# Three-block network with attention, recurrence and seven-product MLPs

A Trainium2 kernel in Tile, and a series of changes to it. Each change is traced through the code, then its result is given.

The kernel runs three blocks over 1024 tokens. For the dense products each fp32 operand is split into a high and a low float32r part, and `mm3` forms each product from three matmuls that accumulate in PSUM. The MLPs of blocks 2 and 3 use a seven-product block scheme: `mlp_up` writes combinations of the hidden blocks to the DRAM tile `hd`, and `mlp_down` walks 28 steps, seven names in `OPS` times four values of `c`. Each step loads weights with `fetch`, loads and splits operands in `prepare`, multiplies in `product`, and at `c == 3` `evacuate` folds four PSUM banks into `u2`, `c11`, `c22` and `u3`, whose finished slices go to `done`. Large tiles share the eight buffers of tag `slot`, smaller ones the pools `wk`, `wp` and `pw`, and the framework's tracked reads and writes order the engines.

## The inputs

The reference program's inputs, by name, type and shape:

~~~text
x: float32 [1, 1024, 1024]
meta_tokens: float32 [16, 1024]
norm_g: float32 [1, 1024]
w_in: float32 [1, 1024, 9216]
conv_w: float32 [1, 31, 1024]
conv_b: float32 [1, 1024]
ln_g: float32 [1, 1024]
ln_b: float32 [1, 1024]
w_conv_out: float32 [1, 1024, 1024]
lb_logits: float32 [2, 1024]
gnorm_g: float32 [1, 1024]
w_rec_out: float32 [1, 1024, 1024]
w_out: float32 [1, 1024, 1024]
final_g: float32 [1024]
mix_norm_g_2: float32 [1, 1024]
w_in_2: float32 [1, 1024, 2816]
rel_bias_2: float32 [1, 8, 257]
conv_w_2: float32 [1, 3, 256]
sg_ln_g_2: float32 [1, 256]
sg_ln_b_2: float32 [1, 256]
sg_w_2: float32 [1, 4, 128, 128]
sg_b_2: float32 [1, 4, 128]
group_norm_g_2: float32 [1, 1024]
w_out_2: float32 [1, 1024, 1024]
mlp_norm_g_2: float32 [1, 1024]
w_up_2: float32 [1, 1024, 4096]
w_down_2: float32 [1, 4096, 1024]
final_norm_g_2: float32 [1024]
w_in_3: float32 [1, 1024, 2568]
b_gate_3: float32 [1, 8]
w_conv_3: float32 [1, 4, 1024]
hn_g_3: float32 [1, 512]
w_pool_3: float32 [1, 4, 128, 128]
pool_scale_3: float32 [1, 512]
w_out_3: float32 [1, 1024, 1024]
ln1_g_3: float32 [1, 1024]
ln1_b_3: float32 [1, 1024]
w_ff1_3: float32 [1, 1024, 4096]
w_ff2_3: float32 [1, 4096, 1024]
ln2_g_3: float32 [1, 1024]
ln2_b_3: float32 [1, 1024]
~~~

## The kernel

This version passes the check below. Parts that the changes do not touch are left out, as marked.

~~~python
from contextlib import ExitStack
import numpy as np
import concourse.bass as bass
from concourse import mybir
F32 = mybir.dt.float32
F32R = mybir.dt.float32r
I32 = mybir.dt.int32
AF = mybir.ActivationFunctionType
ALU = mybir.AluOpType
AX = mybir.AxisListType
PSUM = bass.MemoryType.PSUM
DRAM = bass.MemoryType.DRAM
T = 1024
NM = 16
TM = T + NM
KT = 8
OPS = ("P1", "P2", "P5", "P6", "P7", "P4", "P3")
HALF = 512
XA = NM + HALF
SLOT = 4 * (14 + TM)
WN = 8 * 264
WSPLIT = 4
ALPHA = 2.0 ** 0.25
T2 = ((0, HALF), (HALF, HALF))
NEG = -1e30
VEC_SIZES = (
# ... lines 27 to 31 left out
VECS = {}
NV = 0
# ... lines 34 to 36 left out
class Body:
    def __init__(self, ctx, tc, ins, out):
# ... lines 39 to 41 left out
        self.const = e(tc.tile_pool(name="const", bufs=1))
        self.wp = e(tc.tile_pool(name="wp", bufs=2))
        self.hs = e(tc.tile_pool(name="hs", bufs=8))
        self.dr = e(tc.tile_pool(name="dr", bufs=1, space=DRAM))
        self.psd = e(tc.tile_pool(name="psd", bufs=4, space=PSUM))
        self.pss = e(tc.tile_pool(name="pss", bufs=4, space=PSUM))
        self.wk = e(tc.tile_pool(name="wk", bufs=2))
        nc = self.nc
        c = self.const
        self.vecs = c.tile([128, NV], F32, name="vecs")
        nc.sync.dma_start(out=self.vecs, in_=self.i["vecs"])
        self.ones = c.tile([128, 128], F32, name="ones")
        nc.vector.memset(self.ones, 1.0)
        self.eps6 = c.tile([128, 1], F32, name="eps6")
        nc.vector.memset(self.eps6, 1e-6)
        self.eps5 = c.tile([128, 1], F32, name="eps5")
        nc.vector.memset(self.eps5, 1e-5)
        self.one1 = c.tile([128, 1], F32, name="one1")
        nc.vector.memset(self.one1, 1.0)
    def phase(self, name, bufs=2):
        self.end_phase()
        self.ph = ExitStack()
        self.pw = self.ph.enter_context(self.tc.tile_pool(name="pw" + name, bufs=bufs))
        return self.pw
    def end_phase(self):
        if getattr(self, "ph", None) is not None:
            self.ph.close()
        self.ph = None
    def hp(self):
        return self.tc.high_priority(3000)
    def vec(self, name, j=None, n=1):
        o, k = VECS[name]
        if j is None:
            return self.vecs[:, o:o + k]
        return self.vecs[:, o + j:o + j + n]
    def slot(self, shape, dt=F32, name="slot"):
        return self.hs.tile(shape, dt, tag="slot", name=name)
    def halves(self, name, dt=F32):
        return [self.slot([128, KT, HALF], dt, name=f"{name}{j}") for j in range(2)]
    def weights(self, aps):
        self.wq = list(aps)
        self.wready = []
        self.wnext()
    def wnext(self):
        if not self.wq:
            return
        ap = self.wq.pop(0)
        nc = self.nc
        n = ap.shape[-1]
        with self.tc.high_priority(400):
            raw = self.wp.tile([128, WN], F32, tag="wraw", name="wraw", bufs=1)[:, :n]
            nc.sync.dma_start(out=raw, in_=ap)
            hi = self.wp.tile([128, WN], F32R, tag="whi", name="whi")[:, :n]
            lo = self.wp.tile([128, WN], F32R, tag="wlo", name="wlo")[:, :n]
            for o in range(0, n, n // WSPLIT):
                c = slice(o, o + n // WSPLIT)
                self.split(raw[:, c], hi[:, c], lo[:, c])
        self.wready.append((hi, lo))
    def wget(self, ahead=True):
        if not self.wready:
            self.wnext()
        r = self.wready.pop(0)
        if ahead:
            self.wnext()
        return r
    def split(self, src, hi, lo):
        self.nc.scalar.copy(out=hi, in_=src)
        self.nc.vector.tensor_tensor(out=lo, in0=src, in1=hi.bitcast(F32), op=ALU.subtract)
    def mm3(self, ps, w, x, first, last):
        mm = self.nc.tensor.matmul
        mm(ps, w[0], x[0], start=first, stop=False)
        mm(ps, w[0], x[1], start=False, stop=False)
        mm(ps, w[1], x[0], start=False, stop=last)
    def psum_d(self):
        return self.psd.tile([128, 512], F32, tag="d", name="psd")
    def psum_s(self):
        return self.pss.tile([128, 512], F32, tag="s", name="pss")
    def dense(self, w, f, x, t0=0, n=HALF, kt=KT, ks=None):
        ps = self.psum_d()[:, :n]
        v = [a.rearrange("p (f k c) -> p f k c", k=kt, c=128) for a in w]
        ks = list(ks or range(kt))
        for k in ks:
            y = x(k) if callable(x) else [a[:, k] for a in x]
            self.mm3(ps, [a[:, f, k] for a in v], [a[:, t0:t0 + n] for a in y], k == ks[0], k == ks[-1])
        return ps
    def dense_tok(self, w, x, t0, n=128):
        nf = w[0].shape[-1] // 8
        ps = self.psum_d()[:n, :nf]
        if nf == 256:
            v = [a.rearrange("p (f k c) -> p k f c", k=KT, c=128) for a in w]
        else:
            v = [a.rearrange("p (k c) -> p k c", k=KT) for a in w]
        for k in range(KT):
            self.mm3(ps, [a[:, k, t0:t0 + n] for a in x], [a[:, k] for a in v], k == 0, k == KT - 1)
        return ps
    def colsum(self, src, lhsT=None):
        ps = self.psum_s()[:, :src.shape[-1]]
        self.nc.tensor.matmul(ps, self.ones if lhsT is None else lhsT, src, start=True, stop=True)
        return ps
    def rstd(self, dst, src, scale, eps):
        self.nc.scalar.activation(out=dst, in_=src, func=AF.Sqrt, scale=scale, bias=eps[:dst.shape[0]])
        self.nc.vector.reciprocal(out=dst, in_=dst)
        return dst
    def t(self, tag="t", n=512, dt=F32):
        return self.wk.tile([128, XA], dt, tag=tag, name=tag, bufs=1 if tag == "acc" else 2)[:, :n]
    def p(self, tag, n=TM, **kw):
        return self.pw.tile([128, n], F32, tag=tag, name=tag, **kw)
    def squares(self, c, scale=None):
        V, S = self.nc.vector, self.nc.scalar
        acc = None
        for k in range(KT):
            sq = self.t("acc" if k == 0 else "t")
            kw = {} if scale is None else {"scale": scale[:, k:k + 1]}
            S.activation(out=sq, in_=c(k) if callable(c) else c[:, k], func=AF.Square, **kw)
            if k:
                V.tensor_tensor(out=acc, in0=acc, in1=sq, op=ALU.add)
            else:
                acc = sq
        return acc
    def columns(self, acc):
        n = acc.shape[-1] // 128
        ps = self.psum_s()[:, 0:n]
        for i in range(n):
            self.nc.tensor.matmul(ps[:, i:i + 1], acc[:, 128 * i:128 * i + 128], self.ones[:, 0:1], start=True, stop=True)
        return ps
    def row(self, col):
        n = col.shape[-1]
        ps = self.psum_s()[:, :128 * n]
        for i in range(n):
            self.nc.tensor.matmul(ps[:, 128 * i:128 * i + 128], col[:, i:i + 1].to_broadcast([128, 128]), self.ident,
                                  start=True, stop=True)
        return ps
    def head_wide(self, col):
        wide = self.t("r")
        self.nc.scalar.copy(out=wide.rearrange("p (m c) -> p m c", c=64), in_=col.unsqueeze(2).to_broadcast([128, 8, 64]))
        return wide
    def head_rows(self, wide):
        ps = self.psum_s()
        for m in range(4):
            c = slice(128 * m, 128 * m + 128)
            self.nc.tensor.matmul(ps[:, c], wide[:, c], self.ident, start=True, stop=True)
        return ps
    def col(self):
        return self.wk.tile([128, 4], F32, tag="col", name="col", bufs=8)
    def split_scaled(self, src, scale, hi, lo):
        self.nc.scalar.activation(out=hi, in_=src, func=AF.Copy, scale=scale)
        self.nc.vector.scalar_tensor_tensor(out=lo, in0=src, scalar=scale, in1=hi.bitcast(F32), op0=ALU.mult, op1=ALU.subtract)
    def layernorm_T(self, c, eps, tag="t"):
        V, S = self.nc.vector, self.nc.scalar
        acc = self.t("acc")
        V.tensor_tensor(out=acc, in0=c(0), in1=c(1), op=ALU.add)
        for k in range(2, KT):
            V.tensor_tensor(out=acc, in0=acc, in1=c(k), op=ALU.add)
        mu = self.col()
        S.activation(out=mu, in_=self.columns(acc), func=AF.Copy, scale=1.0 / 1024)
        mu = self.row(mu)
        acc = self.t("acc")
        for k in range(KT):
            V.tensor_tensor(out=c(k), in0=c(k), in1=mu, op=ALU.subtract)
            sq = acc if k == 0 else self.t(tag)
            S.activation(out=sq, in_=c(k), func=AF.Square)
            if k:
                V.tensor_tensor(out=acc, in0=acc, in1=sq, op=ALU.add)
        r = self.row(self.rstd(self.col(), self.columns(acc), 1.0 / 1024, eps))
        for k in range(KT):
            V.tensor_tensor(out=c(k), in0=c(k), in1=r, op=ALU.mult)
    def split_halves(self, src, name, shape=None):
        Y = []
        for hf in range(2):
            y = [self.slot([128, KT, HALF], F32R, name=f"{name}{hf}{j}") for j in range(2)]
            for k in range(KT):
                self.split(src(hf, k), y[0][:, k], y[1][:, k])
            Y.append(y)
        return Y
    def order(self):
        i = self.i
        W = i["w_in"]
        ga, gb, gz, gq, gf, gi, gr, gmc, gmr = range(9)
        o = []
        for p in range(4):
# ... lines 222 to 228 left out
        W = i["w_in_2"]
# ... lines 230 to 236 left out
    def run(self):
        nc = self.nc
        self.weights(self.order())
        self.ident = self.const.tile([128, 128], F32, name="ident")
        nc.sync.dma_start(out=self.ident, in_=self.i["ident"])
        H = self.block1()
        self.block3(*self.block2(H))
        self.end_phase()
    def out_proj(self, Y, w_name, ks, res, alpha, post, start=None, each=None):
        V = self.nc.vector
# ... lines 247 to 274 left out
    def mlp_up(self, B, H, up, late=None):
        nc = self.nc
        V, S, PE = nc.vector, nc.scalar, nc.tensor
        self.phase("m", 4)
        hd = self.dr.tile([128, 4, 7, 4, HALF], F32, name="hd")
        def activate(dst, src=None):
            S.activation(out=dst, in_=dst if src is None else src, func=AF.Relu)
            S.activation(out=dst, in_=dst, func=AF.Square)
            return dst
        def store(p, name, src):
            nc.gpsimd.dma_start(out=hd[:, p // 4, OPS.index(name), p % 4], in_=src)
        def sums(p, b11, b12, b21, b22):
            t2, t3, t4 = (self.p("v", HALF) for _ in range(3))
            V.tensor_tensor(out=t3, in0=b22, in1=b12, op=ALU.subtract)
            V.tensor_tensor(out=b12, in0=b12, in1=b11, op=ALU.subtract)
            V.tensor_tensor(out=t2, in0=b22, in1=b12, op=ALU.subtract)
            V.tensor_tensor(out=t4, in0=b21, in1=t2, op=ALU.subtract)
            for name, x in (("P7", t3), ("P5", b12), ("P6", t2), ("P4", t4)):
                store(p, name, x)
        ws = [self.wget(), self.wget(False)]
        hid = {}
        for hf in range(2):
            if hf:
                (b11, b21), (b12, b22) = ([h[:, 4 * kh:4 * kh + 4] for kh in range(2)] for h in H)
                TT = [self.slot([128, 2, 4, HALF], F32R, name=f"T{j}") for j in range(1, 3)]
# ... lines 300 to 327 left out
        NS = 14
# ... lines 329 to 331 left out
        def load(n):
            if n < NS:
                raw = self.wp.tile([128, WN], F32, tag="wraw", name="wraw", bufs=1)[:, :2048]
                nc.sync.dma_start(out=raw, in_=self.i[up][2 + n])
                st[n]["A"] = {(f + 1, k + 1): raw[:, 1024 * f + 512 * k:1024 * f + 512 * k + 512] for f in range(2) for k in range(2)}
        def prepare(i):
            n, name = seq[i]
            z = st[n]
            if i % 2 == 0:
                tag = ("whi", "wlo")[i // 2 % 2]
                ring.append(self.wp.tile([128, WN], F32R, tag=tag, name=tag)[:, :2048].rearrange("p (o x c) -> p o x c", o=2, x=2))
            op = z[name] = ring[-1][:, i % 2]
            A = z["A"]
            def combine(key, x, y, o, dst=None):
                z[key] = self.p("s", HALF) if dst is None else dst
                V.tensor_tensor(out=z[key], in0=x, in1=y, op=o)
            if name == "P5":
                combine("S", A[2, 1], A[2, 2], ALU.add)
            elif name == "P6":
                combine("S", z["S"], A[1, 1], ALU.subtract, z["S"])
            elif name == "P7":
                combine("S3", A[1, 1], A[2, 1], ALU.subtract)
            elif name == "P3":
                combine("S4", A[1, 2], z["S"], ALU.subtract)
            src = {"P1": A[1, 1], "P2": A[1, 2], "P3": z.get("S4"), "P4": A[2, 2], "P5": z.get("S"), "P6": z.get("S"),
                   "P7": z.get("S3")}[name]
            self.split(src, op[:, 0], op[:, 1])
            if name == "P3":
                load(n + 1)
        def product(i):
            n, name = seq[i]
            z = st[n]
            ps = z["ps"] = self.psum_s() if i % 2 else self.psum_d()
            w, x = z[name], moving[name]
            for k in range(4):
                c = slice(128 * k, 128 * k + 128)
                self.mm3(ps, [w[:, y, c] for y in range(2)], [x[:, y, k] for y in range(2)], k == 0, k == 3)
            def add(dst, src, ps=ps):
                V.tensor_tensor(out=dst, in0=ps, in1=src, op=ALU.add)
                return dst
            with self.hp():
                if name == "P1":
                    z["P1s"] = self.t("r")
                    S.copy(out=z["P1s"], in_=ps)
                elif name == "P2":
                    z["B11"] = activate(add(self.t("t"), z["P1s"]))
                    store(n + 2, "P1", z["B11"])
                elif name == "P5":
                    z["P5s"] = ps
                elif name == "P6":
                    z["U2"] = add(self.t("xr"), z["P1s"])
                elif name == "P7":
                    z["U3"] = add(self.t("acc"), z["U2"])
                    add(z["U2"], z["U2"], z["P5s"])
                    z["B22"] = activate(add(self.t("r"), z["U3"], z["P5s"]))
                    store(n + 2, "P3", z["B22"])
                elif name == "P4":
                    z["B21"] = activate(add(z["U3"], z["U3"]))
                    store(n + 2, "P2", z["B21"])
                elif name == "P3":
                    z["B12"] = activate(add(z["U2"], z["U2"]))
            if name == "P3":
                sums(n + 2, z["B11"], z["B12"], z["B21"], z["B22"])
        AHEAD = 6
        load(0)
# ... lines 397 to 400 left out
            if i >= 0:
                product(i)
        return hd
    def mlp_down(self, hd, res, alpha, down, done, tokens=False, step=None):
        nc = self.nc
        V, S = nc.vector, nc.scalar
        H, saved = [], []
        seq = [(name, c) for name in OPS for c in range(4)]
        blocks = {"P1": (0,), "P2": (1,), "P5": (2, 3), "P6": (0,), "P7": (0, 2), "P4": (3,), "P3": (1,)}
        A, ops, banks = {}, {}, {}
        def fetch(i):
            name, c = seq[i]
            A[i] = self.slot([128, 2, 4 * HALF], name="A")
            for j, x in enumerate(blocks[name]):
                nc.sync.dma_start(out=A[i][:, j], in_=down[c, x])
        def prepare(i):
            name, c = seq[i]
            raw = [self.p("s" if i % 2 or not i else "v", HALF) for _ in range(4)]
            for k in range(4):
                nc.gpsimd.dma_start(out=raw[k], in_=hd[:, c, OPS.index(name), k])
            x = self.slot([128, 2, 4, HALF], F32R, name="Bx")
            w = [self.wp.tile([128, WN], F32R, tag=tag, name=tag)[:, :4 * HALF] for tag in ("whi", "wlo")]
            t = A.pop(i)
            if name == "P5" and c % 2 == 0:
                saved.append(self.slot([128, 2, 4 * HALF], name="S"))
            s = saved[c // 2][:, c % 2] if saved else None
            dst, a, b, o = {"P5": (s, t[:, 0], t[:, 1], ALU.add), "P6": (s, s, t[:, 0], ALU.subtract),
                            "P7": (t[:, 0], t[:, 0], t[:, 1], ALU.subtract), "P3": (t[:, 0], t[:, 0], s, ALU.subtract),
                            }.get(name, (t[:, 0], None, None, None))
            for k in range(4):
                u = slice(HALF * k, HALF * k + HALF)
                if a is not None:
                    V.tensor_tensor(out=dst[:, u], in0=a[:, u], in1=b[:, u], op=o)
                self.split(dst[:, u], w[0][:, u], w[1][:, u])
                self.split(raw[k], x[:, 0, k], x[:, 1, k])
            ops[i] = w, x
        def add(dst, x, y):
            V.tensor_tensor(out=dst, in0=x, in1=y, op=ALU.add)
        def residual(dst, src, hf, fh, m):
            i, j = (hf, fh) if tokens else (fh, hf)
            xr = self.t("xr")
            nc.gpsimd.dma_start(out=xr, in_=res[:, 4 * i + m, HALF * j:HALF * j + HALF])
            V.scalar_tensor_tensor(out=dst, in0=xr, scalar=alpha, in1=src, op0=ALU.mult, op1=ALU.add)
        def evacuate(name, m, ps):
            u2, c11, c22, u3 = H
            if name == "P1":
                S.copy(out=u2[:, m], in_=ps)
                residual(c11[:, m], ps, 0, 0, m)
            elif name == "P2":
                add(c11[:, m], ps, c11[:, m])
            elif name == "P5":
                S.copy(out=c22[:, m], in_=ps)
            elif name == "P6":
                add(u2[:, m], ps, u2[:, m])
            elif name == "P7":
                add(u3[:, m], ps, u2[:, m])
            elif name == "P4":
                add(u3[:, m], ps, u3[:, m])
            elif name == "P3":
                add(u2[:, m], ps, u2[:, m])
                done(1, 0, m, u2[:, m])
        def product(i):
            name, c = seq[i]
            w, x = ops.pop(i)
            if c == 0:
                banks[name] = [(self.psum_s if OPS.index(name) % 2 else self.psum_d)() for _ in range(4)]
            if (name, c) == ("P1", 2):
                for j in range(2):
                    t = self.slot([128, 2, 4, HALF], name=f"sum{j}")
                    H.extend((t[:, 0], t[:, 1]))
            if name == "P4":
                u2, _, c22, u3 = (h[:, c] for h in H)
                add(u2, u2, c22)
                add(c22, c22, u3)
                residual(u3, u3, 0, 1, c)
                residual(c22, c22, 1, 1, c)
                residual(u2, u2, 1, 0, c)
                done(1, 1, c, c22)
            elif name in ("P5", "P3"):
                done(0, int(name == "P3"), c, H[1 if name == "P5" else 3][:, c])
            if step is not None:
                step(name, c)
            for m in range(4):
                ps = banks[name][m]
                for k in range(4):
                    if tokens:
                        a = [x[:, y, k, 128 * m:128 * m + 128] for y in range(2)]
                        b = [y[:, HALF * k:HALF * k + HALF] for y in w]
                    else:
                        a = [y[:, HALF * k + 128 * m:HALF * k + 128 * m + 128] for y in w]
                        b = [x[:, y, k] for y in range(2)]
                    self.mm3(ps, a, b, c == 0 and k == 0, c == 3 and k == 3)
                if c == 3:
                    with self.hp():
                        evacuate(name, m, ps)
        fetch(0)
        fetch(1)
        for i in range(-1, len(seq)):
            if i + 1 < len(seq):
                with self.tc.high_priority(100):
                    prepare(i + 1)
                    if i + 3 < len(seq):
                        fetch(i + 3)
            if i >= 0:
                product(i)
        self.wnext()
        u2, c11, c22, u3 = H
        return [[c11, u3], [u2, c22]]
    def block1(self):
        nc, tc = self.nc, self.tc
        V, S = nc.vector, nc.scalar
        wk = self.phase("1", 4)
        HV = ((0, XA), (XA, HALF))
        X = []
        for hf, (t0, n) in enumerate(HV):
            xf = self.slot([128, KT, n], name="xf")
            for k in range(0, KT, 2):
                nc.sync.dma_start(out=xf[:, k:k + 2], in_=self.i["xT"][:, k:k + 2, t0:t0 + n])
            r = self.t("r", n)
            halves = [slice(u0, u0 + n // 2) for u0 in range(0, n, n // 2)]
            ps = [self.psum_s()[:, :n // 2] for u in halves]
            for k in range(KT):
                sq = self.p("A")[:, :n]
                S.activation(out=sq, in_=xf[:, k], func=AF.Square)
                for u, q in zip(halves, ps):
                    nc.tensor.matmul(q, self.ones, sq[:, u], start=k == 0, stop=k == KT - 1)
            for u, q in zip(halves, ps):
                self.rstd(r[:, u], q, 1.0 / 1024, self.eps6)
            x = [self.slot([128, KT, n], F32R, name=f"X{hf}{j}") for j in range(2)]
            for k in range(KT):
                V.scalar_tensor_tensor(out=xf[:, k], in0=xf[:, k], scalar=self.vec("norm_g", k), in1=r,
                                       op0=ALU.mult, op1=ALU.mult)
                self.split(xf[:, k], x[0][:, k], x[1][:, k])
            X.append(x)
        ALL = ((0, 0, 0, 264), (264, 0, 264, 264), (XA, 1, 0, HALF))
        NOM = ((0, 0, NM, HALF), (HALF, 1, 0, HALF))
        lb = self.const.tile([128, 4, 8], F32, name="lb")
        V.tensor_tensor(out=lb[:, 0], in0=self.vec("lb0"), in1=self.vec("lb1"), op=ALU.max)
        for j in range(2):
            V.tensor_tensor(out=lb[:, 1 + j], in0=self.vec(f"lb{j}"), in1=lb[:, 0], op=ALU.subtract)
            S.activation(out=lb[:, 1 + j], in_=lb[:, 1 + j], func=AF.Exp)
        V.tensor_tensor(out=lb[:, 2], in0=lb[:, 1], in1=lb[:, 2], op=ALU.add)
# ... lines 543 to 545 left out
        od = self.dr.tile([128, KT, T], F32, name="od")
        gates = [self.dr.tile([128, KT, T], F32, name=nm) for nm in ("mconv", "mrec")]
        CA = [self.slot([128, 4, 14 + TM], name=f"CA{j}") for j in range(2)]
        for j in range(2):
            nc.gpsimd.memset(CA[j][:, :, 0:14], 0.0)
        C = lambda hf, k: CA[k // 4][:, k % 4, HALF * hf:HALF * hf + HALF]
        sa = self.slot([128, 2304 + 1152 + 448 + 128], name="hgA")
# ... lines 553 to 616 left out
        O = self.halves("O")
# ... lines 618 to 633 left out
        zd = self.dr.tile([128, KT, T], F32, name="zd")
# ... lines 635 to 643 left out
        def convolved():
            for hf in range(2):
                for k in range(KT):
                    g = self.t("r")
                    nc.gpsimd.dma_start(out=g, in_=zd[:, k, HALF * hf:HALF * hf + HALF])
                    c = C(hf, k)
                    V.tensor_tensor(out=c, in0=c, in1=g, op=ALU.mult)
        M = None
        for src, gate in ((lambda hf, k: O[hf][:, k], gates[1]), (C, gates[0])):
            Y = self.split_halves(src, "Y")
            first = M is None
            if first:
                M = self.halves("M")
# ... lines 657 to 671 left out
        Y = self.split_halves(lambda hf, k: M[hf][:, k], "Ym")
        self.end_phase()
        gg = self.const.tile([128, 8], F32, name="gg")
        V.tensor_tensor(out=gg, in0=self.vec("final_g"), in1=self.vec("mix_g"), op=ALU.mult)
        self.x2 = self.dr.tile([128, KT, T], F32, name="x2")
        self.N = []
        H = self.out_proj(Y, "w_out", range(KT), lambda hf, kt: self.i["xT"][:, kt, NM + HALF * hf:NM + HALF * hf + HALF], None, None,
# ... lines 679 to 696 left out
    def hgrn_head(self, h, f, k, q, v, attn, masks, kT, st, ob, od):
        nc = self.nc
        V, S, PE = nc.vector, nc.scalar, nc.tensor
        unit = lambda m: slice(NM + 128 * m, NM + 128 * m + 128)
        G, g0 = f, NM
        for lv in range(7):
            L = 1 << lv
# ... lines 704 to 757 left out
    def block2(self, _):
        nc, tc = self.nc, self.tc
        V, S, PE = nc.vector, nc.scalar, nc.tensor
        N = self.N
# ... lines 762 to 765 left out
        tril = wk.tile([128, 128], F32, name="tril", bufs=1)
# ... lines 767 to 778 left out
        blk = wk.tile([128, 2], F32, name="blk", bufs=1)
# ... lines 780 to 784 left out
        def project(i):
            w = self.wget()
            for hf in range(2):
                for j in range(2):
                    ps = self.dense(w, j, N[hf])
                    hi, lo = (qk[i % 2][:, j, x, HALF * hf:HALF * hf + HALF] for x in range(2))
                    a = self.t("t")
                    V.scalar_tensor_tensor(out=a, in0=ps, scalar=0.125 if j == 0 else 1.0, in1=rb[hf], op0=ALU.mult, op1=ALU.mult)
                    self.split(a, hi, lo)
                    yield
        def scores(i, e, m, bias, ss):
            nk = min(m + 1, 5)
            c0, b0, n = 128 * (m + 1 - nk), 128 * (5 - nk), 128 * nk
# ... lines 798 to 890 left out
        bs = wk.tile([128, 8, 6], F32, name="bs", bufs=1)
        mv = wk.tile([128, 8, 2], F32, name="mv", bufs=1)
# ... lines 893 to 906 left out
        gr = wk.tile([128, 8, 4], F32, name="gr", bufs=1)
# ... lines 908 to 942 left out
        Z = []
# ... lines 944 to 957 left out
        for k in (4, 5):
            ps = self.psum_s()[:, 0:16]
            for hf in range(2):
                sq = self.t()
                S.activation(out=sq, in_=yb[:, k - 4, HALF * hf:HALF * hf + HALF], func=AF.Square)
                for m in range(4):
                    c = 8 * hf + 2 * m
                    PE.matmul(ps[:, c:c + 2], sq[:, 128 * m:128 * m + 128], blk, start=True, stop=True)
            c = slice(16 * (k - 4), 16 * (k - 4) + 16)
            self.rstd(rs[:, c], ps, 1.0, self.eps6)
            for hf in range(2):
# ... lines 969 to 975 left out
        res = self.dr.tile([128, KT, T], F32, name="res")
        B = []
        def post(hf, h):
            r = self.row(self.rstd(self.col(), self.columns(self.squares(h)), 1.0 / 1024, self.eps6))
            B.append([self.slot([128, 2, 4, HALF], F32R, name=f"B{hf}{j}") for j in range(2)])
            for k in range(KT):
                V.scalar_tensor_tensor(out=h[:, k], in0=h[:, k], scalar=self.vec("mlp_g", k), in1=r, op0=ALU.mult, op1=ALU.mult)
                b = B[hf][k // 4]
                self.split(h[:, k], b[:, 0, k % 4], b[:, 1, k % 4])
        Hn = self.out_proj(Z, "w_out_2", (0, 1, 2, 3, 6, 7, 4, 5), lambda hf, kt: self.x2[:, kt, HALF * hf:HALF * hf + HALF], None, post,
                          each=lambda hf, kt, h: nc.gpsimd.dma_start(out=res[:, kt, HALF * hf:HALF * hf + HALF], in_=h))
        self.x3 = self.dr.tile([128, KT, T], F32, name="x3")
        g = self.vec("fin2_g")
        squares, tiles = {}, []
        def operand(hf, kt, h):
            if len(self.N) == hf:
                self.N.append([self.slot([128, KT, HALF], F32R, name=f"N{hf}{j}") for j in range(2)])
            self.split_scaled(h, g[:, kt:kt + 1], self.N[hf][0][:, kt], self.N[hf][1][:, kt])
        def done(hf, fh, m, h):
            first = hf not in squares
            if first:
                squares[hf] = self.t("r" if hf else "acc")
            sq = squares[hf] if first else self.t("t")
            S.activation(out=sq, in_=h, func=AF.Square)
            if not first:
                V.tensor_tensor(out=squares[hf], in0=squares[hf], in1=sq, op=ALU.add)
            if (hf, fh) == (1, 0):
                operand(hf, m, h)
            else:
                tiles.append((hf, 4 * fh + m, h))
        def step(name, c):
            if name == "P3" and c > 1:
                for x in [x for x in tiles if c == 3 or x[0] == 0]:
                    operand(*x)
                    tiles.remove(x)
        H = self.mlp_down(self.mlp_up(B, Hn, "w_up_2"), res, 1.0, self.i["w_down_2"], done, step=step)
        self.rc, self.rb = [], []
        def scale(hf):
            r = self.rstd(self.col(), self.columns(squares[hf]), 1.0 / 1024, self.eps6)
            rb = self.t("r")
            S.copy(out=rb, in_=self.row(r))
            self.rc.append(r)
            self.rb.append(rb)
        def store(hf):
            for k in range(KT):
                h = H[hf][k // 4][:, k % 4]
                V.scalar_tensor_tensor(out=h, in0=h, scalar=g[:, k:k + 1], in1=self.rb[hf], op0=ALU.mult, op1=ALU.mult)
            for k in range(0, KT, 4):
                nc.gpsimd.dma_start(out=self.x3[:, k:k + 4, HALF * hf:HALF * hf + HALF], in_=H[hf][k // 4])
        return scale, store
    def block3(self, scale, store):
        nc, tc = self.nc, self.tc
        V, S, PE = nc.vector, nc.scalar, nc.tensor
        X, rb, rc = self.N, self.rb, self.rc
        wk = self.phase("3", 2)
        one = lambda name, shape: wk.tile(shape, F32, name=name, bufs=1)
# ... lines 1032 to 1034 left out
        bg = one("bg", [128, 8])
        nc.sync.dma_start(out=bg, in_=self.i["b_gate"])
        ws = [self.wget(), self.wget()]
        for hf in range(2):
            for m in range(4 * hf, 4 * hf + 4):
                ps = self.dense_tok(ws[0], X[hf], 128 * (m % 4))
                with self.hp():
                    S.copy(out=v1[:, m, 0:2, 0:128], in_=ps[:, 0:256].rearrange("p (h c) -> p h c", h=2))
                    V.tensor_copy(out=gt[:, m], in_=ps[:, 256:264])
            scale(hf)
            for m in range(4 * hf, 4 * hf + 4):
                ps = self.dense_tok(ws[1], X[hf], 128 * (m % 4))
                with self.hp():
                    S.copy(out=v1[:, m, 2:4, 0:128], in_=ps.rearrange("p (h c) -> p h c", h=2))
        for m in range(8):
            r = rc[m // 4][:, m % 4:m % 4 + 1]
            V.scalar_tensor_tensor(out=gt[:, m], in0=gt[:, m], scalar=r, in1=bg, op0=ALU.mult, op1=ALU.add)
            S.activation(out=v1[:, m, :, 0:128], in_=v1[:, m, :, 0:128], func=AF.Copy, scale=r)
        for hf in range(2):
            store(hf)
        tri = one("tri", [128, 128])
        nc.sync.dma_start(out=tri, in_=self.i["tri"])
        neg = one("neg", [128, 128])
        nc.sync.dma_start(out=neg, in_=self.i["neg"])
        c3 = lambda ap: ap.rearrange("p (c h) -> p c h", h=4)
        lf, l2 = one("lf", [128, 32]), one("l2", [128, 32])
# ... lines 1061 to 1109 left out
        R = one("R", [32, 128])
# ... lines 1111 to 1197 left out
        for p in range(2):
            w = self.wget()
            for j in range(2):
# ... lines 1201 to 1211 left out
                d = s1[:, 1 + (g + 1) % 2, 16:]
                V.scalar_tensor_tensor(out=d, in0=src[:, 16:], scalar=1.0 / win, in1=s1[:, 0, 16:], op0=ALU.mult, op1=ALU.subtract)
                V.tensor_tensor(out=src[:, 16:32], in0=src[:, 16:32], in1=inv[:, g], op=ALU.mult)
                V.tensor_tensor(out=d[:, 0:16], in0=src[:, 16:32], in1=s1[:, 0, 16:32], op=ALU.subtract)
                for hf in range(2):
                    ps = self.psum_s()
                    PE.matmul(ps, wpl[:, g], d[:, HALF * hf:HALF * hf + HALF], start=True, stop=True)
                    S.activation(out=yp[:, g, HALF * hf:HALF * hf + HALF], in_=ps, func=AF.Copy, scale=self.vec("pool_s", g))
        for p in range(2):
            w = self.wget()
            for j in range(2):
                h = 2 * p + j
                for hf in range(2):
# ... lines 1225 to 1228 left out
                    for i in range(4):
                        PE.transpose(ps[:, 128 * i:128 * i + 128], hh[:, 4 * hf + i, h], self.ident)
                    V.scalar_tensor_tensor(out=o, in0=ps, scalar=self.vec("hn_g", h), in1=o, op0=ALU.mult, op1=ALU.mult)
        Z = []
        for hf in range(2):
            z = [self.slot([128, KT, HALF], F32R, name=f"Zm{hf}{j}") for j in range(2)]
            for k in (4, 5, 6, 7, 0, 1, 2, 3):
                self.split((og if k < 4 else yp)[:, k % 4, HALF * hf:HALF * hf + HALF], z[0][:, k], z[1][:, k])
            Z.append(z)
        self.end_phase()
        B = []
        res = self.dr.tile([128, 8, 1024], F32, name="res")
        def post(hf, h):
            self.layernorm_T(lambda k: h[:, k], self.eps5)
            B.append([self.slot([128, 2, 4, HALF], F32R, name=f"B{hf}{j}") for j in range(2)])
            for k in range(KT):
                S.activation(out=h[:, k], in_=h[:, k], func=AF.Identity, scale=self.vec("ln1_g", k), bias=self.vec("ln1_b", k))
                b = B[hf][k // 4]
                self.split(h[:, k], b[:, 0, k % 4], b[:, 1, k % 4])
        H = self.out_proj(Z, "w_out_3", (4, 5, 6, 7, 0, 1, 2, 3), lambda hf, kt: self.x3[:, kt, HALF * hf:HALF * hf + HALF], ALPHA, post)
        def turn(hf):
            for m in range(4):
                for fh in range(2):
                    ps = self.psum_s()
                    for k in range(4):
                        PE.transpose(ps[:, 128 * k:128 * k + 128], H[hf][:, 4 * fh + k, 128 * m:128 * m + 128], self.ident)
                    t = self.t("acc" if m % 3 == 2 else "xr")
                    (V.tensor_copy if hf and fh else S.copy)(out=t, in_=ps)
                    nc.gpsimd.dma_start(out=res[:, 4 * hf + m, HALF * fh:HALF * fh + HALF], in_=t)
        turn(0)
        hd = self.mlp_up(B, H, "w_ff1_3", lambda: turn(1))
        gb = self.wp.tile([128, WN], F32, tag="wraw", name="ln2", bufs=1)[:, :2048].rearrange("p (j c) -> p j c", j=2)
        nc.sync.dma_start(out=gb, in_=self.i["ln2"])
        bs, mv = self.p("bs", 8 * 12, bufs=1).rearrange("p (c h s) -> p c h s", c=8, h=2), self.p("mv", 8 * 3, bufs=1).rearrange("p (c s) -> p c s", c=8)
        tiles = {}
        def done(hf, fh, m, y):
            c = 4 * hf + m
            V.bn_stats(out=bs[:, c, fh], in_=y)
            if c not in tiles:
                tiles[c] = fh, y
                return
            mu, r, s = (mv[:, c, j:j + 1] for j in range(3))
            V.bn_aggr(out=mv[:, c, 0:2], in_=bs[:, c])
            o, x = tiles[c]
            u, w = slice(HALF * fh, HALF * fh + HALF), slice(HALF * o, HALF * o + HALF)
            V.scalar_tensor_tensor(out=y, in0=y, scalar=mu, in1=gb[:, 0, u], op0=ALU.subtract, op1=ALU.mult)
            self.rstd(r, r, 1.0, self.eps5)
            V.tensor_scalar(out=s, in0=mu, scalar1=r, scalar2=-1.0, op0=ALU.mult, op1=ALU.mult)
            S.activation(out=x, in_=x, func=AF.Identity, scale=r, bias=s)
            nc.gpsimd.tensor_tensor(out=x, in0=x, in1=gb[:, 0, w], op=ALU.mult)
            V.scalar_tensor_tensor(out=y, in0=y, scalar=r, in1=gb[:, 1, u], op0=ALU.mult, op1=ALU.add)
            (V if c == 7 else nc.gpsimd).tensor_tensor(out=x, in0=x, in1=gb[:, 1, w], op=ALU.add)
            nc.sync.dma_start(out=self.out[:, c, u], in_=y)
            nc.sync.dma_start(out=self.out[:, c, w], in_=x)
        self.mlp_down(hd, res, ALPHA, self.i["w_ff2_3"], done, True)
def pairs(w, nf=2):
    k, n = w.shape
    kt = 16 // nf
    return np.ascontiguousarray(
        w.reshape(k // (128 * kt), kt, 128, n // (128 * nf), nf, 128).transpose(0, 3, 2, 4, 1, 5).reshape(-1, 128, 2048))
def cols(v):
    return v.reshape(-1, 128).T
def layout(d):
# ... lines 1292 to 1308 left out
    ok = (j // 64 >= i // 64) & (j // 64 <= i // 64 + 8)
    a["bias"] = np.where(ok[None], d["rel_bias_2"][0][:, np.clip(rel, -128, 128) + 128], np.float32(NEG)).astype(np.float32)
    a["sg_w"] = np.ascontiguousarray(d["sg_w_2"][0].transpose(2, 0, 1))
    a["sg_ln"] = np.ascontiguousarray(np.broadcast_to(np.stack([d["sg_ln_g_2"][0], d["sg_ln_b_2"][0]])[None], (128, 2, 256)))
# ... lines 1313 to 1329 left out
    a["vecs"] = np.ascontiguousarray(np.concatenate([vecs[n] for n in VECS], axis=1))
    a["ident"] = np.eye(128, dtype=np.float32)
    s = np.arange(128)[:, None]
    t = np.arange(128)[None, :]
# ... lines 1334 to 1337 left out
    for lv in range(7):
        L = 1 << lv
# ... lines 1340 to 1345 left out
def kernel(**inputs):
# ... lines 1347 to 1351 left out
    aps = {n[3:-5]: nc.dram_tensor(n, v.shape, mybir.dt.from_np(v.dtype), kind="ExternalInput").ap() for n, v in arrays.items()}
    out = nc.dram_tensor("out_0_dram", (128, 8, 1024), F32, kind="ExternalOutput").ap()
# ... lines 1354 to 1360 left out
~~~

## The check

Each version is built for the chip and then run in the instruction-level simulator with its race detector on. The run must end, and the outputs must be finite and agree with the reference within bounds. A version can fail by a data race (a PSUM bank conflict among them), a semaphore race, a deadlock, NaN or inf, wrong values, a read of memory that it has not written, or a refusal by the build. The simulator fills memory that was never written with NaN and refuses most reads of bytes that still belong to an earlier tile. Tile gives a tile its slot at its first write; tiles of one tag take their slots in the order in which the code first writes them, while other ready work may be reordered; a deadlock over slots is found when the kernel is built.

## Change 1, to the kernel above

~~~diff
--- before.py
+++ after.py
@@ -415,7 +415,7 @@
                 nc.sync.dma_start(out=A[i][:, j], in_=down[c, x])
         def prepare(i):
             name, c = seq[i]
-            raw = [self.p("s" if i % 2 or not i else "v", HALF) for _ in range(4)]
+            raw = [self.p("v" if i % 2 else "s", HALF) for _ in range(4)]
             for k in range(4):
                 nc.gpsimd.dma_start(out=raw[k], in_=hd[:, c, OPS.index(name), k])
             x = self.slot([128, 2, 4, HALF], F32R, name="Bx")
@@ -448,6 +448,7 @@
                 residual(c11[:, m], ps, 0, 0, m)
             elif name == "P2":
                 add(c11[:, m], ps, c11[:, m])
+                done(0, 0, m, c11[:, m])
             elif name == "P5":
                 S.copy(out=c22[:, m], in_=ps)
             elif name == "P6":
@@ -456,6 +457,7 @@
                 add(u3[:, m], ps, u2[:, m])
             elif name == "P4":
                 add(u3[:, m], ps, u3[:, m])
+                done(0, 1, m, u3[:, m])
             elif name == "P3":
                 add(u2[:, m], ps, u2[:, m])
                 done(1, 0, m, u2[:, m])
@@ -493,6 +495,14 @@
                 if c == 3:
                     with self.hp():
                         evacuate(name, m, ps)
+                if (name, c) == ("P7", 3):
+                    u2, _, c22, u3 = (h[:, m] for h in H)
+                    add(u2, u2, c22)
+                    add(c22, c22, u3)
+                    residual(u3, u3, 0, 1, m)
+                    residual(c22, c22, 1, 1, m)
+                    residual(u2, u2, 1, 0, m)
+                    done(1, 1, m, c22)
         fetch(0)
         fetch(1)
         for i in range(-1, len(seq)):
@@ -1005,9 +1015,9 @@
                 tiles.append((hf, 4 * fh + m, h))
         def step(name, c):
             if name == "P3" and c > 1:
-                for x in [x for x in tiles if c == 3 or x[0] == 0]:
-                    operand(*x)
-                    tiles.remove(x)
+                for x in tiles:
+                    if x[0] == c - 2:
+                        operand(*x)
         H = self.mlp_down(self.mlp_up(B, Hn, "w_up_2"), res, 1.0, self.i["w_down_2"], done, step=step)
         self.rc, self.rb = [], []
         def scale(hf):
@@ -1269,17 +1279,14 @@
                 return
             mu, r, s = (mv[:, c, j:j + 1] for j in range(3))
             V.bn_aggr(out=mv[:, c, 0:2], in_=bs[:, c])
-            o, x = tiles[c]
-            u, w = slice(HALF * fh, HALF * fh + HALF), slice(HALF * o, HALF * o + HALF)
-            V.scalar_tensor_tensor(out=y, in0=y, scalar=mu, in1=gb[:, 0, u], op0=ALU.subtract, op1=ALU.mult)
             self.rstd(r, r, 1.0, self.eps5)
             V.tensor_scalar(out=s, in0=mu, scalar1=r, scalar2=-1.0, op0=ALU.mult, op1=ALU.mult)
-            S.activation(out=x, in_=x, func=AF.Identity, scale=r, bias=s)
-            nc.gpsimd.tensor_tensor(out=x, in0=x, in1=gb[:, 0, w], op=ALU.mult)
-            V.scalar_tensor_tensor(out=y, in0=y, scalar=r, in1=gb[:, 1, u], op0=ALU.mult, op1=ALU.add)
-            (V if c == 7 else nc.gpsimd).tensor_tensor(out=x, in0=x, in1=gb[:, 1, w], op=ALU.add)
-            nc.sync.dma_start(out=self.out[:, c, u], in_=y)
-            nc.sync.dma_start(out=self.out[:, c, w], in_=x)
+            for fh, y in (tiles[c], (fh, y)):
+                u = slice(HALF * fh, HALF * fh + HALF)
+                S.activation(out=y, in_=y, func=AF.Identity, scale=r, bias=s)
+                V.tensor_tensor(out=y, in0=y, in1=gb[:, 0, u], op=ALU.mult)
+                nc.gpsimd.tensor_tensor(out=y, in0=y, in1=gb[:, 1, u], op=ALU.add)
+                nc.sync.dma_start(out=self.out[:, c, u], in_=y)
         self.mlp_down(hd, res, ALPHA, self.i["w_ff2_3"], done, True)
 def pairs(w, nf=2):
     k, n = w.shape
~~~

The change adds `done` calls to `evacuate` for P2 and P4, adds a combine-and-residual block after the P7 products while the P4 and P5/P3 blocks at the top of `product` stay, and reworks the `raw` tags, `step` and final normalisation. Two things are to be checked: whether `u2`, `c22` and `u3` are combined exactly once, and whether `done` runs once per `(hf, fh, m)`.

The P7 branch of `evacuate` writes `u3[:, m]`, and the new block at `(name, c) == ("P7", 3)` then runs `add(u2, u2, c22)`, `add(c22, c22, u3)` and three `residual` calls for m = 0 to 3. The `if name == "P4":` block still stands in `product` and runs the same five lines for c = 0 to 3. The sums into `u2` and `c22` are made twice, and each slice of `u2`, `c22` and `u3` receives its residual twice. That gives wrong values, but each operand has been written, so nothing stops there.

P2's evacuation now calls `done(0, 0, m, c11[:, m])`, and `elif name in ("P5", "P3"):` calls `done` for (0, 0, c) again at P5. In `block3` the first call for c = 0 writes `bs[:, 0, 0]` and sets `tiles[0]`. The second finds 0 in `tiles`, does not return, and reaches `V.bn_aggr(out=mv[:, c, 0:2], in_=bs[:, c])`.

That line reads both halves of `bs[:, 0]`. The six values of half 1 are first written by `done(0, 1, 0, ...)` in P4's evacuation, three products later, and `bs` has no memset. The read meets bytes that no write to `bs` has filled, which may still belong to an earlier tile, before any output is compared.

Verdict: it reads memory that it has not written, or goes out of bounds.

Result: the version read memory that it had not written, or went out of bounds.

~~~text
RuntimeError: Attempt to read data for sbuf tensor bs_24706 (id: 1861) accessed memory that's potentially conflicting with
  - mv_12904 (line 902, 
~~~

## Change 2, to the kernel above

~~~diff
--- before.py
+++ after.py
@@ -415,7 +415,7 @@
                 nc.sync.dma_start(out=A[i][:, j], in_=down[c, x])
         def prepare(i):
             name, c = seq[i]
-            raw = [self.p("s" if i % 2 or not i else "v", HALF) for _ in range(4)]
+            raw = [self.p("v" if i % 2 else "s", HALF) for _ in range(4)]
             for k in range(4):
                 nc.gpsimd.dma_start(out=raw[k], in_=hd[:, c, OPS.index(name), k])
             x = self.slot([128, 2, 4, HALF], F32R, name="Bx")
@@ -448,6 +448,7 @@
                 residual(c11[:, m], ps, 0, 0, m)
             elif name == "P2":
                 add(c11[:, m], ps, c11[:, m])
+                done(0, 0, m, c11[:, m])
             elif name == "P5":
                 S.copy(out=c22[:, m], in_=ps)
             elif name == "P6":
@@ -456,6 +457,7 @@
                 add(u3[:, m], ps, u2[:, m])
             elif name == "P4":
                 add(u3[:, m], ps, u3[:, m])
+                done(0, 1, m, u3[:, m])
             elif name == "P3":
                 add(u2[:, m], ps, u2[:, m])
                 done(1, 0, m, u2[:, m])
@@ -468,16 +470,6 @@
                 for j in range(2):
                     t = self.slot([128, 2, 4, HALF], name=f"sum{j}")
                     H.extend((t[:, 0], t[:, 1]))
-            if name == "P4":
-                u2, _, c22, u3 = (h[:, c] for h in H)
-                add(u2, u2, c22)
-                add(c22, c22, u3)
-                residual(u3, u3, 0, 1, c)
-                residual(c22, c22, 1, 1, c)
-                residual(u2, u2, 1, 0, c)
-                done(1, 1, c, c22)
-            elif name in ("P5", "P3"):
-                done(0, int(name == "P3"), c, H[1 if name == "P5" else 3][:, c])
             if step is not None:
                 step(name, c)
             for m in range(4):
@@ -493,6 +485,14 @@
                 if c == 3:
                     with self.hp():
                         evacuate(name, m, ps)
+                if (name, c) == ("P7", 3):
+                    u2, _, c22, u3 = (h[:, m] for h in H)
+                    add(u2, u2, c22)
+                    add(c22, c22, u3)
+                    residual(u3, u3, 0, 1, m)
+                    residual(c22, c22, 1, 1, m)
+                    residual(u2, u2, 1, 0, m)
+                    done(1, 1, m, c22)
         fetch(0)
         fetch(1)
         for i in range(-1, len(seq)):
@@ -1005,9 +1005,9 @@
                 tiles.append((hf, 4 * fh + m, h))
         def step(name, c):
             if name == "P3" and c > 1:
-                for x in [x for x in tiles if c == 3 or x[0] == 0]:
-                    operand(*x)
-                    tiles.remove(x)
+                for x in tiles:
+                    if x[0] == c - 2:
+                        operand(*x)
         H = self.mlp_down(self.mlp_up(B, Hn, "w_up_2"), res, 1.0, self.i["w_down_2"], done, step=step)
         self.rc, self.rb = [], []
         def scale(hf):
@@ -1269,17 +1269,14 @@
                 return
             mu, r, s = (mv[:, c, j:j + 1] for j in range(3))
             V.bn_aggr(out=mv[:, c, 0:2], in_=bs[:, c])
-            o, x = tiles[c]
-            u, w = slice(HALF * fh, HALF * fh + HALF), slice(HALF * o, HALF * o + HALF)
-            V.scalar_tensor_tensor(out=y, in0=y, scalar=mu, in1=gb[:, 0, u], op0=ALU.subtract, op1=ALU.mult)
             self.rstd(r, r, 1.0, self.eps5)
             V.tensor_scalar(out=s, in0=mu, scalar1=r, scalar2=-1.0, op0=ALU.mult, op1=ALU.mult)
-            S.activation(out=x, in_=x, func=AF.Identity, scale=r, bias=s)
-            nc.gpsimd.tensor_tensor(out=x, in0=x, in1=gb[:, 0, w], op=ALU.mult)
-            V.scalar_tensor_tensor(out=y, in0=y, scalar=r, in1=gb[:, 1, u], op0=ALU.mult, op1=ALU.add)
-            (V if c == 7 else nc.gpsimd).tensor_tensor(out=x, in0=x, in1=gb[:, 1, w], op=ALU.add)
-            nc.sync.dma_start(out=self.out[:, c, u], in_=y)
-            nc.sync.dma_start(out=self.out[:, c, w], in_=x)
+            for fh, y in (tiles[c], (fh, y)):
+                u = slice(HALF * fh, HALF * fh + HALF)
+                S.activation(out=y, in_=y, func=AF.Identity, scale=r, bias=s)
+                V.tensor_tensor(out=y, in0=y, in1=gb[:, 0, u], op=ALU.mult)
+                nc.gpsimd.tensor_tensor(out=y, in0=y, in1=gb[:, 1, u], op=ALU.add)
+                nc.sync.dma_start(out=self.out[:, c, u], in_=y)
         self.mlp_down(hd, res, ALPHA, self.i["w_ff2_3"], done, True)
 def pairs(w, nf=2):
     k, n = w.shape
~~~

The change moves the `done` calls and the combine-and-residual block from the top of `product` to `evacuate` and the end of the P7 products, swaps the `raw` tags, and rewrites `step` and the final normalisation. Two things are to be checked: whether `u3` holds its residual before P4 is added, and whether `tiles` holds every entry `step` needs when P3 reaches `c` 2 and 3.

P7's `evacuate` writes `u3[:, m]` as `ps` plus `u2[:, m]`, still without P5. In the same trip over m, the new block adds `c22` to `u2`, adds the bare `u3` to `c22`, and only then applies the three `residual` calls. P4 follows P7 in `OPS`, so its `add(u3[:, m], ps, u3[:, m])` finds the residual already in place and `done(0, 1, m, ...)` sees a complete `u3`. The tracked writes to these slices keep that order.

P2 appends (0, 0..3) to `tiles`, P7 appends (1, 4..7) and P4 appends (0, 4..7). All twelve entries exist when P3 starts. At c = 2, `x[0] == c - 2` selects the eight with hf 0; at c = 3 it selects the four with hf 1. P3's evacuation sends (1, 0..3) straight to `operand`, so all eight `kt` of each half of `self.N` are written.

In `block3` each token tile reaches `done` twice, rows c < 4 from P2 and P4, the others from P7 and P3. Both halves of `bs[:, c]` are written before `bn_aggr`.

Under the swapped tags step 1 is the first to use `v`. Its loads wait for the `v` tiles of `sums` in `mlp_up`, whose readers need nothing of `mlp_down`, and every later step waits for the splits of the step two before it, so these waits end.

Verdict: it passes the check.

Result: the version passed the check.

## Change 3, on top of change 2

~~~diff
--- before.py
+++ after.py
@@ -404,7 +404,9 @@
     def mlp_down(self, hd, res, alpha, down, done, tokens=False, step=None):
         nc = self.nc
         V, S = nc.vector, nc.scalar
-        H, saved = [], []
+        sums = [self.slot([128, 2, 4, HALF], name=f"sum{j}") for j in range(2)]
+        u2, c11, c22, u3 = (x[:, j] for x in sums for j in range(2))
+        saved = [self.slot([128, 2, 4 * HALF], name=f"S{j}") for j in range(2)]
         seq = [(name, c) for name in OPS for c in range(4)]
         blocks = {"P1": (0,), "P2": (1,), "P5": (2, 3), "P6": (0,), "P7": (0, 2), "P4": (3,), "P3": (1,)}
         A, ops, banks = {}, {}, {}
@@ -421,9 +423,7 @@
             x = self.slot([128, 2, 4, HALF], F32R, name="Bx")
             w = [self.wp.tile([128, WN], F32R, tag=tag, name=tag)[:, :4 * HALF] for tag in ("whi", "wlo")]
             t = A.pop(i)
-            if name == "P5" and c % 2 == 0:
-                saved.append(self.slot([128, 2, 4 * HALF], name="S"))
-            s = saved[c // 2][:, c % 2] if saved else None
+            s = saved[c // 2][:, c % 2]
             dst, a, b, o = {"P5": (s, t[:, 0], t[:, 1], ALU.add), "P6": (s, s, t[:, 0], ALU.subtract),
                             "P7": (t[:, 0], t[:, 0], t[:, 1], ALU.subtract), "P3": (t[:, 0], t[:, 0], s, ALU.subtract),
                             }.get(name, (t[:, 0], None, None, None))
@@ -442,7 +442,6 @@
             nc.gpsimd.dma_start(out=xr, in_=res[:, 4 * i + m, HALF * j:HALF * j + HALF])
             V.scalar_tensor_tensor(out=dst, in0=xr, scalar=alpha, in1=src, op0=ALU.mult, op1=ALU.add)
         def evacuate(name, m, ps):
-            u2, c11, c22, u3 = H
             if name == "P1":
                 S.copy(out=u2[:, m], in_=ps)
                 residual(c11[:, m], ps, 0, 0, m)
@@ -455,6 +454,12 @@
                 add(u2[:, m], ps, u2[:, m])
             elif name == "P7":
                 add(u3[:, m], ps, u2[:, m])
+                add(u2[:, m], u2[:, m], c22[:, m])
+                add(c22[:, m], c22[:, m], u3[:, m])
+                residual(u3[:, m], u3[:, m], 0, 1, m)
+                residual(c22[:, m], c22[:, m], 1, 1, m)
+                residual(u2[:, m], u2[:, m], 1, 0, m)
+                done(1, 1, m, c22[:, m])
             elif name == "P4":
                 add(u3[:, m], ps, u3[:, m])
                 done(0, 1, m, u3[:, m])
@@ -466,10 +471,6 @@
             w, x = ops.pop(i)
             if c == 0:
                 banks[name] = [(self.psum_s if OPS.index(name) % 2 else self.psum_d)() for _ in range(4)]
-            if (name, c) == ("P1", 2):
-                for j in range(2):
-                    t = self.slot([128, 2, 4, HALF], name=f"sum{j}")
-                    H.extend((t[:, 0], t[:, 1]))
             if step is not None:
                 step(name, c)
             for m in range(4):
@@ -485,14 +486,6 @@
                 if c == 3:
                     with self.hp():
                         evacuate(name, m, ps)
-                if (name, c) == ("P7", 3):
-                    u2, _, c22, u3 = (h[:, m] for h in H)
-                    add(u2, u2, c22)
-                    add(c22, c22, u3)
-                    residual(u3, u3, 0, 1, m)
-                    residual(c22, c22, 1, 1, m)
-                    residual(u2, u2, 1, 0, m)
-                    done(1, 1, m, c22)
         fetch(0)
         fetch(1)
         for i in range(-1, len(seq)):
@@ -504,7 +497,6 @@
             if i >= 0:
                 product(i)
         self.wnext()
-        u2, c11, c22, u3 = H
         return [[c11, u3], [u2, c22]]
     def block1(self):
         nc, tc = self.nc, self.tc
@@ -1252,8 +1244,8 @@
                     ps = self.psum_s()
                     for k in range(4):
                         PE.transpose(ps[:, 128 * k:128 * k + 128], H[hf][:, 4 * fh + k, 128 * m:128 * m + 128], self.ident)
-                    t = self.t("acc" if m % 3 == 2 else "xr")
-                    (V.tensor_copy if hf and fh else S.copy)(out=t, in_=ps)
+                    t = self.t("xr")
+                    S.copy(out=t, in_=ps)
                     nc.gpsimd.dma_start(out=res[:, 4 * hf + m, HALF * fh:HALF * fh + HALF], in_=t)
         turn(0)
         hd = self.mlp_up(B, H, "w_ff1_3", lambda: turn(1))
~~~

The change creates `sums` and `saved` at the start of `mlp_down`, moves the P7 combine-and-residual work into `evacuate`, and makes `turn` use only `xr` and `S.copy`. Two things are to be checked: whether the `slot` tiles, taking slots at first write, can be granted without a deadlock, and whether the two `xr` buffers suffice for `turn(1)` beside `U2` in `mlp_up`.

A slot is taken at first write, so the early `self.slot` calls hold nothing. `sum0` is taken at P1's evacuation, `S0` and `S1` in `prepare` of P5 at c = 0 and 2, and `sum1` at P5's evacuation, step 11. By then the code has written `prepare(12)` and `fetch(14)`: `sum0`, `S0`, `S1`, `Bx` of 11 and 12, and `A` of 13 and 14 make seven, and `sum1` is the eighth of `bufs=8`.

From there `Bx` of step i+1 is again the eighth, beside four accumulators and `S` tiles, `Bx` of i, and `A` of i+1 and i+2. `A` of i+3 waits for `A` of i+1, whose last readers are in `prepare(i + 1)` and need nothing from step i+3. After `prepare(27)` both `S` tiles are free; two sums, two `Bx` and four `N` make eight.

Each `xr` tile in `turn` is written by one `S.copy` and read by one DMA, then freed. `U2` holds one `xr` buffer from P6 until the `store` calls in `sums`; P7, P4 and P3 take no other. Every wait for an `xr` buffer ends.

Verdict: it passes the check.

Result: the version passed the check.

## Change 4, on top of change 2

~~~diff
--- before.py
+++ after.py
@@ -415,7 +415,7 @@
                 nc.sync.dma_start(out=A[i][:, j], in_=down[c, x])
         def prepare(i):
             name, c = seq[i]
-            raw = [self.p("v" if i % 2 else "s", HALF) for _ in range(4)]
+            raw = [self.p("s" if i % 2 or not i else "v", HALF) for _ in range(4)]
             for k in range(4):
                 nc.gpsimd.dma_start(out=raw[k], in_=hd[:, c, OPS.index(name), k])
             x = self.slot([128, 2, 4, HALF], F32R, name="Bx")
~~~

The change alters the tag of the `raw` tiles in `prepare`, so that the first step and odd steps use `s` and later even steps use `v`. Two things are to be checked: whether steps 0 and 1 can share the four `s` buffers without a slot deadlock, and whether the `v` buffers last used by `sums` in `mlp_up` are released before step 2 loads into them.

For i = 0 and i = 1 the expression gives `s`, whose pool was opened by `self.phase("m", 4)` with four buffers. Step 0 takes all four. Its tiles are read only by `self.split(raw[k], x[:, 0, k], x[:, 1, k])` in `prepare(0)`, which needs `A[0]`, `Bx` and the `whi`/`wlo` tiles of step 0 and nothing of step 1. In code order `prepare(0)` is complete before `prepare(1)` writes its first `s` tile, so each of step 1's four tiles waits for one of step 0's and then gets its buffer. No circle forms.

Step 2 is the first with `v`. `sums` in `mlp_up` takes three `v` tiles, `t2`, `t3` and `t4`, each read by vector subtractions or by a `store` DMA into `hd`. Those readers need only the hidden blocks, nothing of `mlp_down`. The framework releases a tile after all its accessors, so step 2's loads wait for these stores to finish. Later even steps take `v` after the even step before them has split, and odd steps do the same with `s`.

Verdict: it passes the check.

Result: the version passed the check.

## Change 5, to the kernel above

~~~diff
--- before.py
+++ after.py
@@ -448,6 +448,7 @@
                 residual(c11[:, m], ps, 0, 0, m)
             elif name == "P2":
                 add(c11[:, m], ps, c11[:, m])
+                done(0, 0, m, c11[:, m])
             elif name == "P5":
                 S.copy(out=c22[:, m], in_=ps)
             elif name == "P6":
@@ -1269,17 +1270,14 @@
                 return
             mu, r, s = (mv[:, c, j:j + 1] for j in range(3))
             V.bn_aggr(out=mv[:, c, 0:2], in_=bs[:, c])
-            o, x = tiles[c]
-            u, w = slice(HALF * fh, HALF * fh + HALF), slice(HALF * o, HALF * o + HALF)
-            V.scalar_tensor_tensor(out=y, in0=y, scalar=mu, in1=gb[:, 0, u], op0=ALU.subtract, op1=ALU.mult)
             self.rstd(r, r, 1.0, self.eps5)
             V.tensor_scalar(out=s, in0=mu, scalar1=r, scalar2=-1.0, op0=ALU.mult, op1=ALU.mult)
-            S.activation(out=x, in_=x, func=AF.Identity, scale=r, bias=s)
-            nc.gpsimd.tensor_tensor(out=x, in0=x, in1=gb[:, 0, w], op=ALU.mult)
-            V.scalar_tensor_tensor(out=y, in0=y, scalar=r, in1=gb[:, 1, u], op0=ALU.mult, op1=ALU.add)
-            (V if c == 7 else nc.gpsimd).tensor_tensor(out=x, in0=x, in1=gb[:, 1, w], op=ALU.add)
-            nc.sync.dma_start(out=self.out[:, c, u], in_=y)
-            nc.sync.dma_start(out=self.out[:, c, w], in_=x)
+            for fh, y in (tiles[c], (fh, y)):
+                u = slice(HALF * fh, HALF * fh + HALF)
+                S.activation(out=y, in_=y, func=AF.Identity, scale=r, bias=s)
+                V.tensor_tensor(out=y, in0=y, in1=gb[:, 0, u], op=ALU.mult)
+                nc.gpsimd.tensor_tensor(out=y, in0=y, in1=gb[:, 1, u], op=ALU.add)
+                nc.sync.dma_start(out=self.out[:, c, u], in_=y)
         self.mlp_down(hd, res, ALPHA, self.i["w_ff2_3"], done, True)
 def pairs(w, nf=2):
     k, n = w.shape
~~~

The change adds a `done(0, 0, m, ...)` call to the P2 branch of `evacuate` and rewrites the final normalisation as a loop over both halves of a row. Two things are to be checked: whether `done` is called once per `(hf, fh, m)` over the whole of `mlp_down`, and whether the loop pairs the `fh` and `y` saved in `tiles[c]` with the other half.

The P2 branch of `evacuate` now calls `done(0, 0, m, c11[:, m])` for m = 0 to 3. `product` still has `elif name in ("P5", "P3"):`, which at P5 calls `done` with (0, 0, c) and `H[1]`, the same `c11` slices. So (0, 0, m) is delivered twice, while (0, 1, m) comes only at P3. In `block2` this counts the squares of `c11` twice in `squares[0]`, a fault of values that reads nothing unwritten.

The tuple `(tiles[c], (fh, y))` is built before the loop rebinds its names, so it would pair two halves if the second call brought the other one. At P5 both members are half 0 of the same slice.

Before that loop, in `block3`, the P2 call for c = 0 writes `bs[:, 0, 0]` and sets `tiles[0]`. The P5 call passes the `if c not in tiles:` test, and `V.bn_aggr(out=mv[:, c, 0:2], in_=bs[:, c])` reads `bs[:, 0, 1]` too. Its first writer is `done(0, 1, 0, ...)` at P3, and no line clears `bs`. The read meets bytes that no write to `bs` has filled, which may still belong to an earlier tile.

Verdict: it reads memory that it has not written, or goes out of bounds.

Result: the version read memory that it had not written, or went out of bounds.

~~~text
RuntimeError: Attempt to read data for sbuf tensor bs_24624 (id: 1841) accessed memory that's potentially conflicting with
  - mv_12904 (line 893, 
~~~

## Change 6, to the kernel above

~~~diff
--- before.py
+++ after.py
@@ -159,17 +159,18 @@
                 acc = sq
         return acc
     def columns(self, acc):
-        n = acc.shape[-1] // 128
-        ps = self.psum_s()[:, 0:n]
-        for i in range(n):
-            self.nc.tensor.matmul(ps[:, i:i + 1], acc[:, 128 * i:128 * i + 128], self.ones[:, 0:1], start=True, stop=True)
-        return ps
-    def row(self, col):
-        n = col.shape[-1]
-        ps = self.psum_s()[:, :128 * n]
-        for i in range(n):
-            self.nc.tensor.matmul(ps[:, 128 * i:128 * i + 128], col[:, i:i + 1].to_broadcast([128, 128]), self.ident,
-                                  start=True, stop=True)
+        n = acc.shape[-1]
+        ps = self.psum_s()
+        for i, t in enumerate(range(0, n, 128)):
+            m = min(128, n - t)
+            self.nc.tensor.matmul(ps[:m, i:i + 1], acc[:, t:t + m], self.ones[:, 0:1], start=True, stop=True)
+        return ps[:, 0:i + 1]
+    def row(self, col, n=None):
+        n = n or 128 * col.shape[-1]
+        ps = self.psum_s()[:, :n]
+        for i, t in enumerate(range(0, n, 128)):
+            m = min(128, n - t)
+            self.nc.tensor.matmul(ps[:, t:t + m], col[:m, i:i + 1].to_broadcast([m, 128]), self.ident[:m, :m], start=True, stop=True)
         return ps
     def head_wide(self, col):
         wide = self.t("r")
~~~

The change generalises `columns` and `row` to widths that need not be multiples of 128, using partial blocks of `m` partitions and an optional width `n` for `row`. Two things are to be checked: whether every partition of `ps[:, 0:i + 1]` that a caller reads has been written, and whether `row` with `self.ident[:m, :m]` and its default width gives existing callers the same result.

The printed callers of `columns` are `layernorm_T`, `post` in `block2` through `squares`, and `scale`; each passes a `self.t` tile of the default width 512. `range(0, n, 128)` gives t = 0, 128, 256, 384, `m` is 128 each time, and `i` ends at 3. The Trainium skill's page "TensorE: Matmul & The Clock Gate" gives the product as `lhsT.T @ rhs`, so each matmul writes 128 partitions of one column. `ps[:, 0:4]` is written whole, and `self.col()` is 128 by 4, so readers take exactly that. A short last block would leave partitions unwritten, but 512 has none.

In `row`, `n` is None for a caller that passes only `col`, so the width is `128 * col.shape[-1]`, always a whole number of blocks. `m` is 128, `col[:m, i:i + 1]` is the full column, and `self.ident[:m, :m]` is the full 128 by 128 tile. Block i lands in columns 128i to 128i + 127 of `ps`, holding the column's 128 values on every partition. Each matmul has `start=True` and `stop=True`, so no block adds to another.

Verdict: it passes the check.

Result: the version passed the check.

## Change 7, on top of change 2

~~~diff
--- before.py
+++ after.py
@@ -485,14 +485,6 @@
                 if c == 3:
                     with self.hp():
                         evacuate(name, m, ps)
-                if (name, c) == ("P7", 3):
-                    u2, _, c22, u3 = (h[:, m] for h in H)
-                    add(u2, u2, c22)
-                    add(c22, c22, u3)
-                    residual(u3, u3, 0, 1, m)
-                    residual(c22, c22, 1, 1, m)
-                    residual(u2, u2, 1, 0, m)
-                    done(1, 1, m, c22)
         fetch(0)
         fetch(1)
         for i in range(-1, len(seq)):
~~~

The change deletes the block after the P7 products that combined `u2`, `c22` and `u3`, added three residuals and called `done(1, 1, m, c22)`. Two things are to be checked: whether `u2`, `c22` and `u3` still receive their Strassen sums and residuals before `mlp_down` returns them, and whether `done` still receives each `(1, 1, m)` for `squares`, `tiles` and the output stores.

After P7's evacuation, `u3` holds P1, P6 and P7, `u2` holds P1 and P6, and `c22` holds P5 alone. The remaining lines add P4 to `u3` and P3 to `u2`. Nothing adds `c22` to `u2` or `u3` to `c22`, and only `c11` gets a `residual`, in P1. Three of the four returned quarters are wrong, but every slice has been written, so this is a fault of values.

The deleted block held the only `done(1, 1, m, c22)`. In `block2`, `tiles` then has no entry with hf 1, and `step` at c = 3 selects nothing. `self.N[1]` is created by `done(1, 0, m, ...)` through `operand(hf, m, h)`, which writes `kt` 0 to 3 only.

`block3` sets `X` from `self.N` and calls `dense_tok(ws[0], X[hf], 128 * (m % 4))`. At hf = 1, m = 4 the loop over `KT` reaches k = 4, and the first matmul of `mm3` reads `N10[:, 4, 0:128]`. No line wrote it; the bytes still belong to an earlier tile of tag `slot`. The break comes here, before any output is compared.

Verdict: it reads memory that it has not written, or goes out of bounds.

Result: the version read memory that it had not written, or went out of bounds.

~~~text
RuntimeError: Attempt to read data for sbuf tensor N10_18895 (id: 1403) accessed memory that's potentially conflicting with
  - Bx_18627 (line 78, 
~~~
